# Gated mLSTM block followed by two layers of FFN and mixed attention

A Trainium2 kernel in raw Bass, and a series of changes to it. Each change is traced through the code, then its result is given.

SyncE streams weight chunks into a ring of four SBUF slots, with `landed` counts announcing a chunk and `used` counts freeing its slot. TensorE multiplies the chunks into four rotating PSUM banks, and ScalarE or VectorE empties each bank and sends `evacuated`, which `wait_bank` reads before the bank is filled again. The first block applies gated mixing, a convolution, a four-head recurrent cell and a feed-forward network. A `Fori` over two layers then runs a feed-forward network, three kinds of attention and a second feed-forward network. Every engine has its own queue, ordered against the others by semaphores and within itself by `drain` calls or by counts that return through another engine.

## The inputs

The reference program's inputs, by name, type and shape:

~~~text
x: float32 [1, 512, 1024]
c: float32 [1, 1024]
w_ada: float32 [1, 1024, 6144]
b_ada: float32 [1, 6144]
norm1_g: float32 [1, 1024]
w_in: float32 [1, 1024, 8200]
conv_w: float32 [1, 4, 2048]
conv_b: float32 [1, 2048]
mlstm_gate_b: float32 [1, 2, 4]
gmlp_ln_g: float32 [1, 1024]
gmlp_ln_b: float32 [1, 1024]
gmlp_ws: float32 [1, 8, 128, 128]
gmlp_bs: float32 [1, 8, 128]
mlstm_hn_g: float32 [1, 1024]
w_out: float32 [1, 1024, 1024]
norm2_g: float32 [1, 1024]
w_ff1: float32 [1, 1024, 4096]
w_ff2: float32 [1, 4096, 1024]
final_g: float32 [1024]
positions_2: int32 [1, 512]
ffn1_norm_2: float32 [2, 1024]
ffn1_w_gate_2: float32 [2, 1024, 2816]
ffn1_w_up_2: float32 [2, 1024, 2816]
ffn1_w_down_2: float32 [2, 2816, 1024]
mix_norm_2: float32 [2, 1024]
w_in_2: float32 [2, 1024, 2208]
mla_q_norm_2: float32 [2, 384]
mla_w_uq_2: float32 [2, 384, 768]
mla_kv_norm_2: float32 [2, 256]
mla_w_ukv_2: float32 [2, 256, 1024]
diff_lambda_q1_2: float32 [2, 32]
diff_lambda_k1_2: float32 [2, 32]
diff_lambda_q2_2: float32 [2, 32]
diff_lambda_k2_2: float32 [2, 32]
diff_head_norm_2: float32 [2, 64]
w_out_2: float32 [2, 1024, 1024]
ffn2_norm_2: float32 [2, 1024]
ffn2_w_gate_2: float32 [2, 1024, 2816]
ffn2_w_up_2: float32 [2, 1024, 2816]
ffn2_w_down_2: float32 [2, 2816, 1024]
final_norm_2: float32 [1024]
~~~

## The kernel

This version passes the check below. Parts that the changes do not touch are left out, as marked.

~~~python
import math
from contextlib import ExitStack
import numpy as np
import concourse.bass as bass
from concourse import mybir
F32 = mybir.dt.float32
I32 = mybir.dt.int32
ACT = mybir.ActivationFunctionType
ALU = mybir.AluOpType
AX_X = mybir.AxisListType.X
P = 128
S = 512
ST = S // P
D = 1024
DT = D // P
EPS = 1e-6
TWO_PI = 2.0 * math.pi
HEADS = 4
HEAD_DIM = 256
VT = HEAD_DIM // P
GROUPS = 8
CONV_K = 4
FF_TILES = 4 * D // P
LAYERS = 2
F_TILES = 2816 // P
A_HEADS, B_HEADS, C_HEADS = 4, 8, 4
NOPE, ROPE = 64, 32
Q_TILES, KV_TILES = 3, 2
SCALE_A = 64.0**-0.5
SCALE_B = (NOPE + ROPE) ** -0.5
SCALE_C = 32.0**-0.5
N_SLOPES = A_HEADS + C_HEADS
SLOPES = [2.0 ** (-8.0 * (i + 1) / N_SLOPES) for i in range(N_SLOPES)]
LAMBDA_INIT = [0.8 - 0.6 * math.exp(-0.3 * layer) for layer in range(LAYERS)]
WINDOW_PATTERNS = ((128, 1), (512, 4), (2048, 16))
RING = 4
SLOT_UNITS = F_TILES
BANKS = 4
UNIT = P
# ... lines 40 to 47 left out
LAYER_CHUNKS = sum(n for _, n in CHUNKS_2)
LAYER_TILES = sum(n for _, n in TILES_2)
assert LAYER_CHUNKS % RING == 0 and LAYER_TILES % BANKS == 0
SHAPES = {"u": (8, 16, 8, 8), "ga": (8, 16, 8, 8), "qk": (8, 16, 16, 8), "o": (8, 16, 8, 8),
# ... lines 52 to 54 left out
def starts(first, second):
    at, found = 0, {}
    for name, n in first + second:
        found[name] = at
        at += n
    return found
CHUNK0 = starts(CHUNKS_1, CHUNKS_2)
TILE0 = starts(TILES_1, TILES_2)
IN_LAYER = {name for name, _ in CHUNKS_2 + TILES_2}
# ... lines 64 to 71 left out
N_COLS = N_COLS_1 + LAYERS * N_COLS_2
IDENT, SWAP, ONES, MEAN256, HEAD_ONES = range(5)
N_CONSTS = 5
MAPS = ([("A", h, 0) for h in range(A_HEADS)] + [("B", h, 0) for h in range(B_HEADS)]
        + [("C", h, c) for h in range(C_HEADS) for c in range(2)])
OUTPUTS = [m for m, (kind, _, c) in enumerate(MAPS) if kind != "C" or c == 1]
DVE_READ = [m for m, (kind, _, _) in enumerate(MAPS) if kind != "B"]
SEQUENCE = [("scores", 0)]
# ... lines 80 to 83 left out
Q_IN, KV_IN, PE_IN, QC_IN, KC_IN, QA_IN, KA_IN = 0, 3, 5, 6, 8, 10, 12
def build(nc: bass.Bass, A: dict, out: bass.AP):
    with ExitStack() as ctx:
        names = {}
        def sb(name, shape, dtype=F32):
            return ctx.enter_context(nc.sbuf_tensor(name, shape, dtype))
        def sem(name):
            if name not in names:
                names[name] = ctx.enter_context(nc.semaphore(name))
            return names[name]
# ... lines 94 to 103 left out
        ps = ctx.enter_context(nc.psum_tensor("ps", [P, 8, S], F32))
        ident, swap, ones = consts[:, IDENT, :], consts[:, SWAP, :], consts[:, ONES, :]
        def part(at, tiles, width=S):
            return arena[:, at:at + tiles * width].rearrange("p (t s) -> p t s", t=tiles)
# ... lines 108 to 149 left out
        lam_in = sb("lam_in", [P, LAYERS, 4, 32])
        lam_w = sb("lam_w", [P, 32])
        lam_s = sb("lam_s", [P, 4])
        pos_i = sb("pos_i", [P, S + ST], I32)
        soft = sb("soft", [P, 2, 4, ST])
        mx, neg_mx, rsum, rinv = range(4)
        def chunk(name, c, it, per_it, layer):
            at = CHUNK0[name] + c
            return at % RING, at // RING + it * (per_it // RING) + layer * (LAYER_CHUNKS // RING)
        def bank(name, t, it, per_it, layer):
            at = TILE0[name] + t
            return at % BANKS, at // BANKS + it * (per_it // BANKS) + layer * (LAYER_TILES // BANKS)
        def wait(eng, name, value):
            if not (isinstance(value, int) and value <= 0):
                eng.wait_ge(sem(name), value)
        def wait_chunk(pe, name, c, it=0, per_it=0, layer=0):
            slot, before = chunk(name, c, it, per_it, layer)
            pe.wait_ge(sem(f"landed{slot}"), 16 * before + 16)
        def wait_bank(pe, name, t, it=0, per_it=0, layer=0):
            b, before = bank(name, t, it, per_it, layer)
            wait(pe, f"evacuated{b}", before)
        def wait_evacuated(eng, name, t, it=0, per_it=0, layer=0):
            b, before = bank(name, t, it, per_it, layer)
            eng.wait_ge(sem(f"evacuated{b}"), before + 1)
        def evacuated(name, t):
            return sem(f"evacuated{(TILE0[name] + t) % BANKS}")
        def bank_ap(name, t):
            return ps[:, (TILE0[name] + t) % BANKS, :]
        def steps(eng, total, per_body, body):
            full = total // per_body
            if full > 1:
                with eng.Fori(0, full) as it:
                    body(it, range(per_body))
            elif full == 1:
                body(0, range(per_body))
            if total % per_body:
                body(full, range(total % per_body))
        def wait_tile(eng, name, u, it=0, layer=0):
            K, upc, total, per = SHAPES[name]
            it, u = it + u // per, u % per
            unit = u * K + K - 1
            if (unit + 1) % upc == 0:
                slot, before = chunk(name, unit // upc, it, per * K // upc, layer)
                eng.wait_ge(sem(f"used{slot}"), before + 1)
            else:
                mids = [x for x in range(per) if (x * K + K) % upc]
                all_mids = sum(1 for x in range(total) if (x * K + K) % upc)
                eng.wait_ge(sem(f"{name}_tile"), mids.index(u) + 1 + it * len(mids) + layer * all_mids)
        def pe_product(pe, name, moving, layer=0):
            K, upc, total, per = SHAPES[name]
            per_chunks = per * K // upc
            def body(it, places):
                for u in places:
                    for k in range(K):
                        unit = u * K + k
                        if unit % upc == 0:
                            wait_chunk(pe, name, unit // upc, it, per_chunks, layer)
                        if k == 0:
                            wait_bank(pe, name, u, it, per, layer)
                        slot = (CHUNK0[name] + unit // upc) % RING
                        w = ring[:, slot, (unit % upc) * UNIT:(unit % upc + 1) * UNIT]
                        mm = nc.tensor.matmul(bank_ap(name, u), w, moving(k), start=(k == 0), stop=(k == K - 1))
                        if (unit + 1) % upc == 0:
                            mm.then_inc(sem(f"used{slot}"), 1)
                        elif k == K - 1:
                            mm.then_inc(sem(f"{name}_tile"), 1)
            steps(nc.tensor, total, per, body)
# ... lines 217 to 230 left out
        def wait_token_tile(eng, name, half, st, layer=0, halves=2):
            if st == ST - 1:
                slot, before = chunk(name, 2 * half + 1, 0, 0, layer)
                eng.wait_ge(sem(f"used{slot}"), before + 1)
            else:
                eng.wait_ge(sem(f"{name}_tile"), 3 * half + st + 1 + layer * 3 * halves)
        SQUARES = [0, 8, 16]
        SQ_LAYER = [0, 8, 16, 19, 21]
        SQ_PER_LAYER = 29
        def norm_at(j, layer):
            return (j, SQUARES[j]) if j < 3 else (j + 5 * layer, 24 + SQ_LAYER[j - 3] + SQ_PER_LAYER * layer)
        N_LAST = 3 + 5 * LAYERS
        def sq_parity(j, t):
            return ((SQUARES[j] if j < 3 else 24 + SQ_LAYER[j - 3] if j < 8 else 0) + t) % 2
        def act_square(act, q, slot_buf, src):
            wait(act, "sq_added", q - 1)
            nc.scalar.activation(slot_buf, src, ACT.Square).then_inc(sem("sq_made"), 1)
        def dve_add_square(dve, q, slot_buf):
            dve.wait_ge(sem("sq_made"), q + 1)
            nc.vector.tensor_tensor(ssq[:, :], ssq[:, :], slot_buf, ALU.add).then_inc(sem("sq_added"), 1)
            dve.drain()
        def pe_norm(pe, n, last_square):
            pe.wait_ge(sem("sq_added"), last_square)
            for st in range(ST):
                mm = nc.tensor.matmul(ps[:, 7, st:st + 1], ssq[:, st * P:(st + 1) * P], ones[:, 0:1],
                                      start=True, stop=True)
            mm.then_inc(sem("nrm_sum"), 1)
            pe.wait_ge(sem("nrm_diag"), n + 1)
            nc.tensor.matmul(ps[:, 6, :], ones, ssq[:, :], start=True, stop=True).then_inc(sem("nrm_scale"), 1)
# ... lines 260 to 272 left out
        def act_norm(act, n):
            act.wait_ge(sem("nrm_recip"), n + 1)
            nc.scalar.activation(nrm[:, 2, :], nrm[:, 1, :], ACT.Sqrt).then_inc(sem("nrm_root"), 1)
        def scaled(dve, dst, src, gain, name):
            nc.vector.scalar_tensor_tensor(dst, src, gain, ps[:, 6, :], ALU.mult, ALU.mult)\
                .then_inc(sem(name), 1)
        block = ctx.enter_context(nc.Block())
        @block.sync
        def _(sp):
            def load(name, src, units, total, per, layer=0):
                n_all = total
                def body(it, places):
                    for c in places:
                        slot, before = chunk(name, c, it, per, layer)
                        wait(sp, f"used{slot}", before)
                        nc.sync.dma_start(ring[:, slot, 0:units * UNIT], src[layer * n_all + it * per + c, :, :])\
                            .then_inc(sem(f"landed{slot}"), 16)
                steps(nc.sync, total, per, body)
            def load_one(name, src, units, total, layer):
                for c in range(total):
                    slot, before = chunk(name, c, 0, 0, layer)
                    wait(sp, f"used{slot}", before)
                    nc.sync.dma_start(ring[:, slot, 0:units * UNIT], src[layer * total + c, :, :])\
                        .then_inc(sem(f"landed{slot}"), 16)
# ... lines 297 to 338 left out
        def _(pe):
# ... lines 340 to 362 left out
            for half in range(2):
                wait(pe, "ws_base", 4 * half)
                nc.tensor.matmul(ps[:, 4, :], ones, ws_t[:, 4 * half:4 * half + 4, :], start=True, stop=True)\
                    .then_inc(sem("ws_sums"), 1)
# ... lines 367 to 379 left out
            for n in range(2 * HEADS):
                hd, which = n // 2, n % 2
                wait(pe, "spread_read", n - 1)
                pick = consts[0:HEADS, IDENT, hd:hd + 1].to_broadcast([HEADS, P])
                nc.tensor.matmul(ps[:, 4 + which, :], pick, rows[:, 4 + which, :], start=True, stop=True)\
# ... lines 385 to 391 left out
            def cell_scores(hd):
                for j in range(ST):
                    t = ST * hd + j
                    wait_bank(pe, "cell", t)
                    for v in range(VT):
                        mm = nc.tensor.matmul(bank_ap("cell", t)[:, 0:S - j * P],
                                              kf[:, VT * hd + v, j * P:(j + 1) * P],
                                              qf[:, VT * hd + v, j * P:S], start=(v == 0), stop=(v == VT - 1))
                    mm.then_inc(sem("cell_tile"), 1)
            def cell_sums(hd):
                wait(pe, "cell_h", VT * hd)
                for v in range(VT + 1):
                    for j in range(ST):
# ... lines 405 to 410 left out
            def cell_norm(hd):
                mean = consts[:, MEAN256, :]
                pe.wait_ge(sem("cell_h"), VT * hd + VT)
                wait(pe, "cell_var_read", hd)
                for v in range(VT):
                    mm = nc.tensor.matmul(ps[:, 7, :], mean, qf[:, VT * hd + v, :], start=(v == 0), stop=(v == VT - 1))
                mm.then_inc(sem("cell_mean"), 1)
                pe.wait_ge(sem("cell_sq"), VT * hd + VT)
                for v in range(VT):
                    mm = nc.tensor.matmul(ps[:, 7, :], mean, tmp[:, v, :], start=(v == 0), stop=(v == VT - 1))
                mm.then_inc(sem("cell_var"), 1)
# ... lines 422 to 437 left out
            def ffn(name, down, normed, hidden, n, last_sq, layer):
                pe_norm(pe, n, last_sq)
                pe.wait_ge(sem(normed), DT * layer + DT)
                pe_product(pe, name, lambda k: xn[:, k, :], layer)
                pe.wait_ge(sem(hidden), F_TILES * layer + F_TILES)
                pe_product(pe, down, lambda k: hid2[:, k, :], layer)
            with nc.tensor.Fori(0, LAYERS) as layer:
# ... lines 445 to 450 left out
                pe_token_product(pe, "in_v", 0, 0, layer)
                pe.wait_ge(sem("in_copied"), 14 * layer + 14)
                nc.tensor.matmul(ps[:, 5, :], swap, proj[:, PE_IN, :], start=True, stop=True)\
                    .then_inc(sem("swapped"), 1)
# ... lines 455 to 470 left out
                for t in range(ST):
# ... lines 472 to 476 left out
                    mm.then_inc(sem("uv_tile" if t < ST - 1 else f"used{slot}"), 1)
                pe.wait_ge(sem("uq_copied"), 6 * layer + 6)
                for t in range(2):
                    pe.wait_ge(sem("roped"), 3 * layer + t + 1)
# ... lines 481 to 496 left out
                def scores(m):
                    for i in range(ST):
                        if m == 0:
                            if i == 0:
                                for t in range(ST):
                                    wait_evacuated(pe, "uv", t, layer=layer)
                        elif MAPS[m - 1][0] == "B":
                            pe.wait_ge(sem("exps"), (layer * len(MAPS) + m - 1) * ST + i + 1)
                        else:
                            pe.wait_ge(sem("scores_read"), (layer * len(DVE_READ) + DVE_READ.index(m - 1)) * ST + i + 1)
                        pairs = operands(m, i)
                        for n, (a, b) in enumerate(pairs):
                            mm = nc.tensor.matmul(ps[:, i, :], a, b, start=(n == 0), stop=(n == len(pairs) - 1))
                        mm.then_inc(sem("scores"), 1)
                def values(m):
                    kind, hd, _ = MAPS[m]
                    if kind == "A":
                        return v_ac, 64 * hd
                    if kind == "C":
                        return v_ac, 256 + 64 * hd
                    return v_b, 64 * hd
# ... lines 518 to 521 left out
                    def weigh(kt):
                        pe.wait_ge(sem("probs_t"), (layer * len(OUTPUTS) + o) * ST + kt + 1)
                        lo = 64 * (o % 2)
                        nc.tensor.matmul(ps[lo:lo + 64, 6 + o // 2 % 2, :], src[:, kt, at:at + 64], probs_t[:, kt, :],
                                         start=(kt == 0), stop=(kt == ST - 1)).then_inc(sem("weighed"), 1)
# ... lines 527 to 550 left out
        def _(act):
            act.wait_ge(sem("in_cols"), 16)
            nc.scalar.activation(cact, cols[:, COL1["c"]:COL1["c"] + DT], ACT.Silu).then_inc(sem("cact"), 1)
            act.wait_ge(sem("lam_dots"), 1)
            nc.scalar.activation(lam_s[:, :], lam_s[:, :], ACT.Exp).then_inc(sem("lam_exp"), 1)
            act.wait_ge(sem("in_x"), 16)
            for t in range(DT):
# ... lines 558 to 563 left out
            for half in range(2):
                for st in range(ST):
                    t = ST * half + st
                    wait_token_tile(act, "v", half, st)
                    nc.scalar.activation(v_tok[:, st, half * S:(half + 1) * S], bank_ap("v", t), ACT.Gelu_apprx_tanh)\
                        .then_inc(evacuated("v", t), 1)
            for t in range(8):
                wait_tile(act, "u", t)
                nc.scalar.activation(gu[:, t, :], bank_ap("u", t), ACT.Gelu_apprx_tanh)\
                    .then_inc(evacuated("u", t), 1)
            act.wait_ge(sem("v_var"), 1)
            nc.scalar.activation(nrm[:, 2, :], nrm[:, 1, :], ACT.Sqrt).then_inc(sem("v_root"), 1)
# ... lines 576 to 581 left out
            for t in range(8):
                wait_tile(act, "ga", t)
                wait(act, "ga_used", t - 3)
                nc.scalar.activation(tmp[:, t % 4, :], bank_ap("ga", t), ACT.Sigmoid)\
                    .then_inc(evacuated("ga", t), 1)
            for n in range(2 * HEADS):
                act.wait_ge(sem("spread"), n + 1)
                dst = (neg_m, e_mt)[n % 2]
                nc.scalar.activation(dst[:, n // 2, :], ps[:, 4 + n % 2, :], ACT.Copy).then_inc(sem("spread_read"), 1)
            for t in range(16):
                act.wait_ge(sem("conv"), t + 1)
                dst = qf[:, t, :] if t < 8 else kf[:, t - 8, :]
                nc.scalar.activation(dst, tmp[:, t % 4, :], ACT.Silu).then_inc(sem("qk_silu"), 1)
            for half in range(2):
                for st in range(ST):
                    t = ST * half + st
                    wait_token_tile(act, "mv", half, st)
                    nc.scalar.activation(mv[:, st, half * S:(half + 1) * S], bank_ap("mv", t), ACT.Copy)\
                        .then_inc(evacuated("mv", t), 1)
            for t in range(8):
                wait_tile(act, "o", t)
                nc.scalar.activation(so[:, t, :], bank_ap("o", t), ACT.Sigmoid).then_inc(evacuated("o", t), 1)
            for t in range(8):
                wait_tile(act, "gb", t)
                wait(act, "gb_used", t - 3)
                nc.scalar.activation(tmp[:, t % 4, :], bank_ap("gb", t), ACT.Sigmoid)\
                    .then_inc(evacuated("gb", t), 1)
            def cell_exp(hd):
                for j in range(ST):
                    act.wait_ge(sem("cell_arg"), ST * hd + j + 1)
                    w = cell_w[:, j, 0:S - j * P]
                    nc.scalar.activation(w, w, ACT.Exp).then_inc(sem("cell_exp"), 1)
# ... lines 614 to 631 left out
            def ff1(it, places):
                for u in places:
                    wait_tile(act, "ff1", u, it)
                    wait(act, f"ff1_squared{u % 4}", it * 2 + u // 4)
                    nc.scalar.activation(tmp[:, u % 4, :], bank_ap("ff1", u), ACT.Relu)\
                        .then_inc(evacuated("ff1", u), 1)
            steps(nc.scalar, 32, 8, ff1)
            def ff2(it, places):
                for u in places:
                    wait_evacuated(act, "ff2", u, it, 4)
                    act_square(act, SQUARES[2] + it * 4 + u, tmp[:, u % 2, :], h[:, it * 4 + u, :])
# ... lines 643 to 649 left out
                tab = (cos_t, sin_t)[n]
                nc.scalar.activation(tab, tab, ACT.Sin).then_inc(sem("sines"), 1)
            def ffn(name, down, base_q, layer):
                def up(it, places):
                    for u in places:
                        if u % 2:
                            continue
                        wait_tile(act, name, u, it, layer)
                        f = u // 2
                        wait(act, f"{name}_used{f}", it + layer * UP_USES[f])
                        nc.scalar.activation(tmp2[:, f, :], bank_ap(name, u), ACT.Silu)\
                            .then_inc(evacuated(name, u), 1)
                steps(nc.scalar, 44, 8, up)
                def dn(it, places):
                    for u in places:
                        wait_evacuated(act, down, u, it, 4, layer)
                        act_square(act, base_q + it * 4 + u, tmp2[:, SQ_FIRST[down] + (u + SQ_OFF[down]) % 2, :],
                                   h[:, it * 4 + u, :])
                steps(nc.scalar, 8, 4, dn)
            with nc.scalar.Fori(0, LAYERS) as layer:
                act_norm(act, norm_at(3, layer)[0])
                ffn("up_a", "down_a", norm_at(4, layer)[1], layer)
                act_norm(act, norm_at(4, layer)[0])
                for t in range(1, 14, 2):
                    wait_tile(act, "in", t, 0, layer)
                    nc.scalar.activation(proj[:, t, :], bank_ap("in", t), ACT.Copy).then_inc(evacuated("in", t), 1)
                for t in range(ST):
                    wait_token_tile(act, "in_v", 0, t, layer, 1)
                    nc.scalar.activation(v_ac[:, t, :], bank_ap("in_v", t), ACT.Copy)\
                        .then_inc(evacuated("in_v", t), 1)
                act.wait_ge(sem("in_copied"), 14 * layer + 14)
                for j, first, count in ((5, Q_IN, Q_TILES), (6, KV_IN, KV_TILES)):
                    n, q = norm_at(j, layer)
                    for t in range(count):
                        act_square(act, q + t, tmp2[:, sq_parity(j, t), :], proj[:, first + t, :])
                    act_norm(act, n)
                for t in range(6):
                    wait_tile(act, "uq", t, 0, layer)
                    dst = qb[:, t, :] if t < 4 else qr[:, t - 4, :]
                    nc.scalar.activation(dst, bank_ap("uq", t), ACT.Copy).then_inc(evacuated("uq", t), 1)
                act.drain()
                nc.scalar.activation(lam_w[:, 0:1], lam_w[:, 0:1], ACT.Copy).then_inc(sem("uq_copied"), 6)
                for t in range(4):
                    act.wait_ge(sem("uk_tile"), 4 * layer + t + 1)
                    nc.scalar.activation(kb[:, t, :], bank_ap("uk", t), ACT.Copy).then_inc(evacuated("uk", t), 1)
                for t in range(ST):
                    if t < ST - 1:
                        act.wait_ge(sem("uv_tile"), 3 * layer + t + 1)
                    else:
                        slot, before = chunk("ukv", 0, 0, 0, layer)
                        act.wait_ge(sem(f"used{slot}"), before + 1)
                    nc.scalar.activation(v_b[:, t, :], bank_ap("uv", t), ACT.Copy).then_inc(evacuated("uv", t), 1)
                def scores(m):
                    kind = MAPS[m][0]
                    scale = {"A": SCALE_A, "B": SCALE_B, "C": SCALE_C}[kind]
                    if kind == "B":
                        o = OUTPUTS.index(m - 2)
                        act.wait_ge(sem("turned"), (layer * len(OUTPUTS) + o) * ST + ST)
                    for i in range(ST):
                        act.wait_ge(sem("maxima"), (layer * len(MAPS) + m) * ST + i + 1)
                        dst = probs[m % 2][:, i, :]
                        src = ps[:, i, :] if kind == "B" else dst
                        nc.scalar.activation(dst, src, ACT.Exp, bias=soft[:, m % 2, neg_mx, i:i + 1], scale=scale,
                                             accum_out=soft[:, m % 2, rsum, i:i + 1]).then_inc(sem("exps"), 1)
                def output(m):
                    o = OUTPUTS.index(m)
                    for kt in range(ST):
                        act.wait_ge(sem("turned"), (layer * len(OUTPUTS) + o) * ST + kt + 1)
                        if o:
                            act.wait_ge(sem("weighed"), (layer * len(OUTPUTS) + o - 1) * ST + kt + 1)
                        nc.scalar.activation(probs_t[:, kt, :], ps[:, 4 + kt % 2, :], ACT.Copy)\
                            .then_inc(sem("probs_t"), 1)
# ... lines 722 to 737 left out
        def _(dve):
            nc.vector.memset(ssq[:, :], 0.0)
            dve.wait_ge(sem("in_lam"), 16)
            dve.wait_ge(sem("in_cols"), 16)
            dve.wait_ge(sem("in_consts"), 16)
            for layer in range(LAYERS):
                for n in range(2):
                    nc.vector.tensor_tensor(lam_w[:, :], lam_in[:, layer, 2 * n, :], lam_in[:, layer, 2 * n + 1, :],
                                            ALU.mult)
                    dve.drain()
                    nc.vector.tensor_reduce(lam_s[:, 2 * layer + n:2 * layer + n + 1], lam_w[:, :], AX_X, ALU.add)
                    dve.drain()
            nc.vector.memset(lam_w[:, 0:1], 0.0).then_inc(sem("lam_dots"), 1)
            dve.wait_ge(sem("lam_exp"), 1)
            for layer in range(LAYERS):
                at = N_COLS_1 + layer * N_COLS_2
                neg, head = at + COL2["neg_lam"], at + COL2["head"]
                nc.vector.tensor_scalar(cols[:, neg:neg + 1], lam_s[:, 2 * layer + 1:2 * layer + 2],
                                        -LAMBDA_INIT[layer], None, ALU.add)
                dve.drain()
                nc.vector.tensor_tensor(cols[:, neg:neg + 1], cols[:, neg:neg + 1], lam_s[:, 2 * layer:2 * layer + 1],
                                        ALU.subtract)
                nc.vector.tensor_scalar(cols[:, head:head + 1], cols[:, head:head + 1], 1.0 - LAMBDA_INIT[layer],
                                        None, ALU.mult)
            for t in range(DT):
                dve_add_square(dve, t, tmp[:, t % 2, :])
            def ada(it, places):
                for c in places:
                    slot, before = chunk("ada", c, it, 4, 0)
                    dve.wait_ge(sem(f"used{slot}"), before + 1)
                    at = it * 8 + 2 * c
                    nc.vector.tensor_tensor(mod[:, bass.ds(at, 2)], bank_ap("ada", c)[:, 0:2],
                                            cols[:, bass.ds(COL1["b_ada"] + at, 2)], ALU.add)\
                        .then_inc(evacuated("ada", c), 1)
            steps(nc.vector, 24, 4, ada)
            dve.drain()
# ... lines 774 to 809 left out
            dve.drain()
            nc.vector.tensor_scalar(rows[:, 4, :], rows[:, 6, :], -1.0, None, ALU.mult)
            nc.vector.tensor_tensor(rows[:, 5, :], rows[:, 3, :], rows[:, 6, :], ALU.add).then_inc(sem("m_rows"), 1)
            for g in range(GROUPS):
# ... lines 814 to 818 left out
            for g in range(GROUPS):
                dve.wait_ge(sem("mix_tile"), g + 1)
                base = mix_base[:, g:g + 1, :].to_broadcast([P, ST, P])
                nc.vector.scalar_tensor_tensor(merged[:, g, :].rearrange("p (b t) -> p b t", b=ST),
                                               bank_ap("mix", g).rearrange("p (b t) -> p b t", b=ST),
                                               cols[:, COL1["ln_g"] + g:COL1["ln_g"] + g + 1], base,
                                               ALU.mult, ALU.add).then_inc(evacuated("mix", g), 1)
                wait_evacuated(dve, "u", g)
                dve.drain()
                nc.vector.tensor_tensor(merged[:, g, :], merged[:, g, :], gu[:, g, :], ALU.mult)
            dve.drain()
            for t in range(8):
                wait_evacuated(dve, "ga", t)
                nc.vector.tensor_tensor(merged[:, t, :], merged[:, t, :], tmp[:, t % 4, :], ALU.mult)\
                    .then_inc(sem("ga_used"), 1)
            dve.drain()
            for t in range(16):
                wait_tile(dve, "qk", t % 8, t // 8)
                wait(dve, "qk_silu", t - 3)
                acc, src = tmp[:, t % 4, :], bank_ap("qk", t % 8)
                def tap(j, t=t):
                    return cols[:, COL1["conv_w"] + 16 * j + t:COL1["conv_w"] + 16 * j + t + 1]
                nc.vector.tensor_scalar(acc, src, tap(CONV_K - 1), cols[:, COL1["conv_b"] + t:COL1["conv_b"] + t + 1],
                                        ALU.mult, ALU.add)
                for back in range(1, CONV_K):
                    dve.drain()
                    last = nc.vector.scalar_tensor_tensor(acc[:, back:S], src[:, 0:S - back], tap(CONV_K - 1 - back),
                                                          acc[:, back:S], ALU.mult, ALU.add)
                last.then_inc(evacuated("qk", t % 8), 1)
                dve.drain()
                nc.vector.memset(lam_w[:, 0:1], 0.0).then_inc(sem("conv"), 1)
            dve.wait_ge(sem("a_cols"), 1)
            nc.vector.tensor_copy(stat[:, 24:40], ps[:, 7, 0:ST * HEADS])
            dve.drain()
            for t in range(8):
                wait_evacuated(dve, "gb", t)
                wait_evacuated(dve, "o", t)
                nc.vector.tensor_tensor(so[:, t, :], so[:, t, :], tmp[:, t % 4, :], ALU.mult)\
                    .then_inc(sem("gb_used"), 1)
            dve.wait_ge(sem("spread_read"), 2 * HEADS)
            def cell_args(hd):
                for j in range(ST):
                    nc.vector.tensor_scalar(cell_w[:, j, 0:S - j * P], neg_m[:, hd, j * P:S], a_col[:, j, hd:hd + 1],
                                            0.0, ALU.add, ALU.min).then_inc(sem("cell_arg"), 1)
            def cell_weights(hd):
                wait(dve, "cell_sums", hd)
                for j in range(ST):
                    t = ST * hd + j
                    dve.wait_ge(sem("cell_tile"), t + 1)
                    dve.wait_ge(sem("cell_masked"), t + 1)
                    nc.vector.scalar_tensor_tensor(cell_s[:, j, 0:S - j * P], bank_ap("cell", t)[:, 0:S - j * P],
                                                   HEAD_DIM**-0.5, cell_w[:, j, 0:S - j * P], ALU.mult, ALU.mult)\
                        .then_inc(evacuated("cell", t), 1)
            def cell_out(hd):
                dve.wait_ge(sem("cell_sums"), hd + 1)
# ... lines 874 to 884 left out
                dve.wait_ge(sem("cell_mean"), hd + 1)
                for v in range(VT):
                    nc.vector.tensor_tensor(qf[:, VT * hd + v, :], qf[:, VT * hd + v, :], ps[:, 7, :], ALU.subtract)\
                        .then_inc(sem("cell_centred"), 1)
                dve.wait_ge(sem("cell_var"), hd + 1)
                nc.vector.tensor_scalar(tmp[:, 2, :], ps[:, 7, :], EPS, None, ALU.add)\
                    .then_inc(sem("cell_var_read"), 1)
                dve.drain()
                nc.vector.reciprocal(e_mt[:, hd, :], tmp[:, 2, :]).then_inc(sem("cell_recip"), 1)
                dve.drain()
            cell_args(0)
            cell_weights(0)
            for hd in range(HEADS):
                if hd + 1 < HEADS:
                    dve.drain()
                    cell_args(hd + 1)
                    cell_weights(hd + 1)
                cell_out(hd)
            for hd in range(HEADS):
# ... lines 904 to 916 left out
            for t in range(8):
                wait_tile(dve, "out1", t)
                nc.vector.scalar_tensor_tensor(h[:, t, :], bank_ap("out1", t), mod[:, 16 + t:17 + t], h[:, t, :],
                                               ALU.mult, ALU.add).then_inc(evacuated("out1", t), 1)
                dve_add_square(dve, SQUARES[1] + t, tmp[:, t % 2, :])
            dve_norm(dve, 1, D)
            for k in range(DT):
                scaled(dve, xn[:, k, :], h[:, k, :], gain2[:, k:k + 1], "scaled2")
            def ff1(it, places):
                for u in places:
                    wait_evacuated(dve, "ff1", u, it, 8)
                    nc.vector.tensor_tensor(hid1[:, it * 8 + u, :], tmp[:, u % 4, :], tmp[:, u % 4, :], ALU.mult)\
                        .then_inc(sem(f"ff1_squared{u % 4}"), 1)
            steps(nc.vector, 32, 8, ff1)
            dve.drain()
            nc.vector.memset(lam_w[:, 0:1], 0.0).then_inc(sem("hid1_ready"), FF_TILES)
            def ff2(it, places):
                for u in places:
                    wait_tile(dve, "ff2", u, it)
                    t = it * 4 + u
                    nc.vector.scalar_tensor_tensor(h[:, t, :], bank_ap("ff2", u), mod[:, bass.ds(40 + t, 1)],
                                                   h[:, t, :], ALU.mult, ALU.add)\
                        .then_inc(evacuated("ff2", u), 1)
                    dve_add_square(dve, SQUARES[2] + t, tmp[:, u % 2, :])
            steps(nc.vector, 8, 4, ff2)
# ... lines 942 to 944 left out
            dve.drain()
            nc.vector.memset(lam_w[:, 0:1], 0.0).then_inc(sem("block1_done"), 1)
            for t in range(DT):
                dve_add_square(dve, 24 + t, tmp2[:, t % 2, :])
# ... lines 949 to 961 left out
            ROUND = 12582912.0
            HIGH = 6.28125
            LOW = TWO_PI - HIGH
            for tab, quarter in ((cos_t, 0.25), (sin_t, 0.0)):
# ... lines 966 to 974 left out
                dve.drain()
                nc.vector.tensor_scalar(tab, tab, -3.1415925, None, ALU.max).then_inc(sem("angles"), 1)
            dve.wait_ge(sem("sines"), 2)
            nc.vector.tensor_scalar(sin_t, sin_t, cols[:, COL1["sin_sign"]:COL1["sin_sign"] + 1], None, ALU.mult)
            dve.drain()
            def col(name, n=0):
                return lcols[:, COL2[name] + n:COL2[name] + n + 1]
            def ffn(name, down, normed, hidden, gain, n, base_q, layer):
# ... lines 983 to 985 left out
                def up(it, places):
                    for u in places:
# ... lines 988 to 992 left out
                        nc.vector.tensor_tensor(hid2[:, it * 4 + f, :], bank_ap(name, u), tmp2[:, f, :], ALU.mult)\
                            .then_inc(evacuated(name, u), 1)
                        dve.drain()
                        nc.vector.memset(lam_w[:, 0:1], 0.0).then_inc(sem(f"{name}_used{f}"), 1)
                steps(nc.vector, 44, 8, up)
                dve.drain()
                nc.vector.memset(lam_w[:, 0:1], 0.0).then_inc(sem(hidden), F_TILES)
                def dn(it, places):
                    for u in places:
                        wait_tile(dve, down, u, it, layer)
                        nc.vector.scalar_tensor_tensor(h[:, it * 4 + u, :], bank_ap(down, u), 0.5,
                                                       h[:, it * 4 + u, :], ALU.mult, ALU.add)\
                            .then_inc(evacuated(down, u), 1)
                        dve_add_square(dve, base_q + it * 4 + u,
                                       tmp2[:, SQ_FIRST[down] + (u + SQ_OFF[down]) % 2, :])
                steps(nc.vector, 8, 4, dn)
            with nc.vector.Fori(0, LAYERS) as layer:
# ... lines 1010 to 1016 left out
                for t in range(0, 14, 2):
                    wait_tile(dve, "in", t, 0, layer)
                    nc.vector.tensor_copy(proj[:, t, :], bank_ap("in", t)).then_inc(evacuated("in", t), 1)
                for t in range(1, 14, 2):
                    wait_evacuated(dve, "in", t, 0, 0, layer)
                dve.drain()
                nc.vector.memset(lam_w[:, 0:1], 0.0).then_inc(sem("in_copied"), 14)
                def rope(dst, count):
                    dve.wait_ge(sem("swapped"), count)
                    nc.vector.tensor_tensor(tmp2[:, 2, :], ps[:, 5, :], sin_t, ALU.mult)
                    nc.vector.tensor_tensor(dst, dst, cos_t, ALU.mult)
                    dve.drain()
                    nc.vector.tensor_tensor(dst, dst, tmp2[:, 2, :], ALU.add).then_inc(sem("roped"), 1)
                rope(proj[:, PE_IN, :], 3 * layer + 1)
                for j, first, count, gain, name, width in (
                        (5, Q_IN, Q_TILES, "qn", "q_normed", Q_TILES * P),
                        (6, KV_IN, KV_TILES, "kvn", "kv_normed", KV_TILES * P)):
                    n, q = norm_at(j, layer)
                    for t in range(count):
                        dve_add_square(dve, q + t, tmp2[:, sq_parity(j, t), :])
                    dve_norm(dve, n, width)
                    for t in range(count):
                        scaled(dve, proj[:, first + t, :], proj[:, first + t, :], col(gain, t), name)
                for t in range(2):
                    dve.wait_ge(sem("uq_copied"), 6 * layer + 6)
                    rope(qr[:, t, :], 3 * layer + 2 + t)
                def scores(m):
                    kind, hd, c = MAPS[m]
                    scale = {"A": SCALE_A, "B": SCALE_B, "C": SCALE_C}[kind]
                    st = soft[:, m % 2, :, :]
                    if kind == "A":
                        dve.wait_ge(sem("in_log_c"), 16)
                        if hd == 0:
                            wait_evacuated(dve, "uv", ST - 1, layer=layer)
                            wait_evacuated(dve, "uq", 5, layer=layer)
                        dve.drain()
                        for i in range(ST):
                            nc.vector.scalar_tensor_tensor(bias_a[:, i, :], dist[:, i, :],
                                                           -SLOPES[2 * hd] / SCALE_A, log_c[:, i, :],
                                                           ALU.mult, ALU.add)
                        dve.drain()
                    if kind != "B" and m >= 2 and not (kind == "C" and c == 0 and hd > 0):
                        o = OUTPUTS.index(m - 2)
                        dve.wait_ge(sem("turned"), (layer * len(OUTPUTS) + o) * ST + ST)
                    for i in range(ST):
                        dve.wait_ge(sem("scores"), (layer * len(MAPS) + m) * ST + i + 1)
                        dst = probs[m % 2][:, i, :]
                        if kind == "A":
                            nc.vector.tensor_tensor(dst, ps[:, i, :], bias_a[:, i, :], ALU.add)\
                                .then_inc(sem("scores_read"), 1)
                        elif kind == "C":
                            nc.vector.scalar_tensor_tensor(dst, dist[:, i, :], -SLOPES[2 * hd + 1] / SCALE_C,
                                                           ps[:, i, :], ALU.mult, ALU.add)\
                                .then_inc(sem("scores_read"), 1)
                        dve.drain()
                        nc.vector.tensor_reduce(st[:, mx, i:i + 1], ps[:, i, :] if kind == "B" else dst, AX_X, ALU.max)
                        dve.drain()
                        nc.vector.tensor_scalar(st[:, neg_mx, i:i + 1], st[:, mx, i:i + 1], -scale, None, ALU.mult)\
                            .then_inc(sem("maxima"), 1)
                def output(m):
# ... lines 1077 to 1100 left out
                def take_pair(pair):
                    dve.wait_ge(sem("weighed"), (layer * len(OUTPUTS) + 2 * pair + 2) * ST)
                    nc.vector.tensor_copy(mixed[:, pair, :], ps[:, 6 + pair % 2, :]).then_inc(sem("mixed"), 1)
# ... lines 1104 to 1117 left out
                for t in range(DT):
                    wait_tile(dve, "out2", t, 0, layer)
                    nc.vector.tensor_tensor(h[:, t, :], h[:, t, :], bank_ap("out2", t), ALU.add)\
                        .then_inc(evacuated("out2", t), 1)
                    dve_add_square(dve, q + t, tmp2[:, sq_parity(7, t), :])
                ffn("up_b", "down_b", "xn_b", "hid_b", "ffn_b", n, norm_at(3, layer + 1)[1], layer)
# ... lines 1124 to 1126 left out
UP_USES = [F_TILES // 4 + (f < F_TILES % 4) for f in range(4)]
SQ_FIRST = {"down_a": 0, "down_b": 0}
SQ_OFF = {"down_a": (24 + 8) % 2, "down_b": (24 + 29) % 2}
def columns(v):
    return np.ascontiguousarray(v.reshape(-1, P).T)
def units(w, order, upc):
    K = w.shape[0] // P
    w = w[:, order].reshape(K, P, -1, P).transpose(2, 0, 1, 3).reshape(-1, upc, P, P)
    return np.ascontiguousarray(w.transpose(0, 2, 1, 3).reshape(-1, P, upc * P))
def wide(w):
    K = w.shape[0] // P
    return np.ascontiguousarray(w.reshape(K // 4, 4, P, S).transpose(0, 2, 1, 3).reshape(-1, P, 4 * S))
def lay_out(x):
    f = {k: np.asarray(v) for k, v in x.items()}
    A = {}
# ... lines 1142 to 1172 left out
    kpe = np.tile(b0 + 640 + np.arange(ROPE), 4)
# ... lines 1174 to 1198 left out
    parts += [np.tile(inv, P // half)[:, None], np.tile(sign, P // ROPE)[:, None]]
    for layer in range(LAYERS):
        parts += [columns(f[k][layer]) for k in ("ffn1_norm_2", "mix_norm_2", "mla_q_norm_2", "mla_kv_norm_2",
                                                 "ffn2_norm_2")]
        parts += [columns(np.tile(f["diff_head_norm_2"][layer], 2)), np.zeros((P, 1), np.float32)]
# ... lines 1204 to 1221 left out
def kernel(**inputs):
# ... lines 1223 to 1226 left out
    aps = {name: nc.dram_tensor(f"in_{name}", a.shape, mybir.dt.from_np(a.dtype), kind="ExternalInput").ap()
           for name, a in arrays.items()}
    out = nc.dram_tensor("out_t", (P, DT, S), F32, kind="ExternalOutput").ap()
# ... lines 1230 to 1234 left out
~~~

## The check

Each version is built for the chip and then run in the instruction-level simulator with its race detector on. The run must end, and the outputs must be finite and agree with the reference within bounds. A version can fail by a data race (a PSUM bank conflict among them), a semaphore race, a deadlock, NaN or inf, wrong values, a read of memory that it has not written, or a refusal by the build. The simulator fills memory that was never written with NaN and refuses most reads of bytes that still belong to an earlier tile.

## Change 1, to the kernel above

~~~diff
--- before.py
+++ after.py
@@ -831,7 +831,6 @@
                 wait_evacuated(dve, "ga", t)
                 nc.vector.tensor_tensor(merged[:, t, :], merged[:, t, :], tmp[:, t % 4, :], ALU.mult)\
                     .then_inc(sem("ga_used"), 1)
-            dve.drain()
             for t in range(16):
                 wait_tile(dve, "qk", t % 8, t // 8)
                 wait(dve, "qk_silu", t - 3)
~~~

The change removes the `dve.drain()` between the loop that multiplies `merged` by the `ga` sigmoids and the convolution loop. Two things are to be checked: whether the convolution's first writes to `tmp[:, t % 4, :]` come after the `ga` multiplies have read those slots, and whether every later access to `merged` is ordered after those multiplies have written it.

Each `ga` multiply reads `tmp[:, t % 4, :]` and sends `ga_used`; over eight trips slot 0 is read by multiplies 0 and 4. ScalarE refills a slot after `wait(act, "ga_used", t - 3)`, which for t = 7 asks for 4. VectorE's wait for that last sigmoid therefore returns knowledge of multiplies 0 to 3 only. Convolution trip 0 writes `tmp[:, 0, :]` as `acc`. It waits for `qk_tile` at 1, sent by a TensorE matmul, and `wait(dve, "qk_silu", t - 3)` has the value -3 and emits nothing. Neither count is sent by multiply 4.

Issue order does not fill the gap: the Trainium skill's "VectorE: DVE Perf Modes" says the flush after each operation is no data-visibility fence. Its measured staleness is that of a read after a write; for this write after a read, with three multiplies intervening, it says nothing of a chip's numbers, but the check's ordering rule is broken.

For `merged`, the `dve.drain()` before the first `scalar_tensor_tensor` finishes all eight multiplies, so later VectorE accesses follow them. The write of slot 0 races with multiply 4's read.

Verdict: it fails with a data race.

Result: the version failed with a data race.

~~~text
RaceCondition: Single-core race (core 0)
WRITE(arena) without proper synchronization with prior op READ(arena) which is DVE instruction #122, but this WRITE is only synchronized with DVE instructions through #121.
Prior Instruction I-6035 : DVE TensorTensor wait:S[evacuated0]>=14 out=[dt.float32@arena_set+2048:[[30720, 128], [1, 512]]] in=[dt.float32@arena_set+2048:[[30720, 128], [1, 512]], dt.float32@arena_set+20480:[[30720, 128], [1, 512]]] op=AluOpType.mult  update:S[ga_used]++1
[cut]
~~~

## Change 2, to the kernel above

~~~diff
--- before.py
+++ after.py
@@ -1038,18 +1038,16 @@
                     for t in range(count):
                         scaled(dve, proj[:, first + t, :], proj[:, first + t, :], col(gain, t), name)
                 for t in range(2):
-                    dve.wait_ge(sem("uq_copied"), 6 * layer + 6)
                     rope(qr[:, t, :], 3 * layer + 2 + t)
                 def scores(m):
                     kind, hd, c = MAPS[m]
                     scale = {"A": SCALE_A, "B": SCALE_B, "C": SCALE_C}[kind]
                     st = soft[:, m % 2, :, :]
                     if kind == "A":
+                        dve.drain()
                         dve.wait_ge(sem("in_log_c"), 16)
                         if hd == 0:
                             wait_evacuated(dve, "uv", ST - 1, layer=layer)
-                            wait_evacuated(dve, "uq", 5, layer=layer)
-                        dve.drain()
                         for i in range(ST):
                             nc.vector.scalar_tensor_tensor(bias_a[:, i, :], dist[:, i, :],
                                                            -SLOPES[2 * hd] / SCALE_A, log_c[:, i, :],
~~~

The change drops VectorE's waits on `uq_copied` and on the evacuation of `uq` tile 5, and moves a `dve.drain()` in `scores` ahead of the waits. Two things are to be checked: whether the `swapped` wait in `rope` orders ScalarE's copies into `qr` before VectorE touches them, and whether earlier VectorE accesses to `bias_a` are finished before it is rewritten.

ScalarE's six `uq` copies, the last two into `qr`, are followed by `act.drain()` and a `lam_w` copy that adds 6 to `uq_copied`. TensorE itself holds at `pe.wait_ge(sem("uq_copied"), 6 * layer + 6)` before its `for t in range(2):` trips. The layer's first `swapped` count comes from the matmul on `proj[:, PE_IN, :]`. `rope` on `qr[:, t, :]` waits for 3 * layer + 2 + t, the two further counts, and multiplies `ps[:, 5, :]`, TensorE's swap of that same tile. VectorE thus receives through `swapped` the value it used to await directly.

In `scores`, only waits now stand between `dve.drain()` and the first `scalar_tensor_tensor` into `bias_a`. Waits issue nothing to the datapath, so the drain still finishes the previous A map's reads of `bias_a[:, i, :]`. The second drain, after the rewriting loop, stays in place.

The dropped wait on `uq` tile 5 is contained in the wait on `uv` tile 3: ScalarE issues that copy after the `act.drain()` that closes all six `uq` copies.

Verdict: it passes the check.

Result: the version passed the check.

## Change 3, to the kernel above

~~~diff
--- before.py
+++ after.py
@@ -589,7 +589,7 @@
                 dst = (neg_m, e_mt)[n % 2]
                 nc.scalar.activation(dst[:, n // 2, :], ps[:, 4 + n % 2, :], ACT.Copy).then_inc(sem("spread_read"), 1)
             for t in range(16):
-                act.wait_ge(sem("conv"), t + 1)
+                wait_evacuated(act, "qk", t)
                 dst = qf[:, t, :] if t < 8 else kf[:, t - 8, :]
                 nc.scalar.activation(dst, tmp[:, t % 4, :], ACT.Silu).then_inc(sem("qk_silu"), 1)
             for half in range(2):
@@ -656,7 +656,8 @@
                             continue
                         wait_tile(act, name, u, it, layer)
                         f = u // 2
-                        wait(act, f"{name}_used{f}", it + layer * UP_USES[f])
+                        b, before = bank(name, u + 1, it, 8, layer)
+                        act.wait_ge(sem(f"evacuated{b}"), before - 1)
                         nc.scalar.activation(tmp2[:, f, :], bank_ap(name, u), ACT.Silu)\
                             .then_inc(evacuated(name, u), 1)
                 steps(nc.scalar, 44, 8, up)
@@ -677,7 +678,7 @@
                     wait_token_tile(act, "in_v", 0, t, layer, 1)
                     nc.scalar.activation(v_ac[:, t, :], bank_ap("in_v", t), ACT.Copy)\
                         .then_inc(evacuated("in_v", t), 1)
-                act.wait_ge(sem("in_copied"), 14 * layer + 14)
+                wait_evacuated(act, "in", 12, layer=layer)
                 for j, first, count in ((5, Q_IN, Q_TILES), (6, KV_IN, KV_TILES)):
                     n, q = norm_at(j, layer)
                     for t in range(count):
~~~

The change replaces ScalarE's waits on `conv`, the `_used` semaphores and `in_copied` with waits on `evacuated` counts. Two things are to be checked: whether `before - 1` on the bank of tile `u + 1` means that the last multiply reading `tmp2[:, f, :]` is finished, and whether the wait for `in` tile 12 covers every write to the `proj` tiles that `act_square` reads.

ScalarE skips odd `u`, and the multiply that reads `tmp2[:, f, :]` sends `evacuated` for the odd tile, u + 1. `bank` adds it * (8 // 4), two counts per trip, and 8 is a multiple of 4, so the previous trip's tile u + 1 shares the bank. It is evacuation (before - 2) + 1 = before - 1. `wait_bank` fills a bank only after its preceding tile is emptied, so that count means this multiply is finished. On trip 0 of the next layer, eight `down` tiles, two per bank, follow the product's last multiplies, so before - 1 includes them.

`act_square` reads `proj` tiles 0 to 4; VectorE writes 0, 2 and 4, ScalarE 1 and 3. With four banks, TensorE waits for tile t - 4 before tile t, so issuing tile 12 follows the evacuation of tiles 0 to 8. VectorE's copy of tile 12 waits for that matmul, and ScalarE waits for the copy, which covers ScalarE's own writes too.

For `qk`, `last` sends `evacuated` on completion, after drains behind the earlier taps, so `acc` is whole.

Verdict: it passes the check.

Result: the version passed the check.
